# A change to a kernel

A Trainium2 kernel in Tile for eight cores. Each change is traced through the code before it is run; then its result is given, and at the end why.

## The inputs

From the reference program:

~~~python
D_MODEL = 1024
BATCH = 1
SEQ = 256
DEPTH = 2
N_BRANCH = 4
BRANCH_WIDTH = D_MODEL // 4
EPS = 1e-6
CONV_CH = BRANCH_WIDTH
CONV_K = 31
GLA_HEADS = 4
GLA_DV = BRANCH_WIDTH // GLA_HEADS
GLA_DK = GLA_DV // 2
GLA_RANK = 16
GLA_TAU = 16.0
GLA_CHUNK = 64
ATT_HEADS = 4
ATT_KV_HEADS = 2
ATT_HD = BRANCH_WIDTH // ATT_HEADS
ATT_GROUP = ATT_HEADS // ATT_KV_HEADS
WINDOW = 128
ATT_BLOCK = 128
ROPE_THETA = 500000.0
ROPE_DIM = ATT_HD // 4
POOL_WIDTHS = (2, 4, 8, 16)
POOL_GROUP = BRANCH_WIDTH // len(POOL_WIDTHS)
D_FF = 4 * D_MODEL
IN_SPLITS = (
    2 * CONV_CH,
    GLA_HEADS * GLA_DK,
    GLA_HEADS * GLA_DK,
    GLA_HEADS * GLA_DV,
    GLA_HEADS * GLA_DV,
    2 * GLA_RANK,
    ATT_HEADS * ATT_HD,
    ATT_KV_HEADS * ATT_HD,
    ATT_KV_HEADS * ATT_HD,
    len(POOL_WIDTHS) * POOL_GROUP,
    N_BRANCH * D_MODEL,
)
D_IN = int(sum(IN_SPLITS))
IN_OFFSETS = [int(o) for o in np.cumsum(IN_SPLITS)[:-1]]
_first_inputs = setup_float32
~~~

The reference program's inputs, by name, type and shape, before any split over the cores:

~~~text
x: bfloat16 [1, 256, 1024]
norm_mix_g: bfloat16 [2, 1024]
w_in: bfloat16 [2, 1024, 6176]
conv_w: bfloat16 [2, 31, 256]
conv_b: bfloat16 [2, 256]
conv_ln_g: bfloat16 [2, 256]
conv_ln_b: bfloat16 [2, 256]
gla_w_up: bfloat16 [2, 2, 16, 128]
gla_b_up: bfloat16 [2, 2, 128]
gla_norm_g: bfloat16 [2, 256]
attn_sink: bfloat16 [2, 4]
pool_w: bfloat16 [2, 4, 64, 64]
pool_scale: bfloat16 [2, 256]
w_branch: bfloat16 [2, 4, 256, 1024]
w_out: bfloat16 [2, 1024, 1024]
norm_ffn_g: bfloat16 [2, 1024]
w_ffn_up: bfloat16 [2, 1024, 4096]
w_ffn_down: bfloat16 [2, 4096, 1024]
final_norm_g: bfloat16 [1024]
~~~

## The kernel

This version passes the check below. Parts that the changes do not touch are left out, as marked.

~~~python
import numpy as np
# ... lines 2 to 8 stand in the diff
ALU = mybir.AluOpType
AX = mybir.AxisListType
L = 2
T = 256
EPS = 1e-6
RG = [list(range(8))]
EIGHT = ("core_a", "core_b", "hbm")
GCLAMP = 2.0 ** 57
# ... lines 17 to 27 left out
def _tables():
    t = np.arange(T)
    ident = np.eye(128, dtype=np.float32)
    U = np.zeros((2, 128, 2, 4, T), np.float32)
    SM = np.zeros((2, 128, 2, 2, 128), np.float32)
    AM = np.zeros((2, 128, T), np.float32)
    for half in range(2):
        for ch in range(2):
            s = half * 128 + ch * 64
# ... lines 37 to 40 left out
            ub = bwd - bwd[:, s + 32][:, None]
# ... lines 42 to 49 left out
        AM[half] = np.where(np.abs(i[:, None] - t[None, :]) <= 128, 0.0, -1e30)
# ... lines 51 to 64 left out
    PM = np.zeros((128, 64), np.float32)
# ... lines 66 to 68 left out
    REPK = np.zeros((128, 128), np.float32)
    REPQ = np.zeros((128, 2, 128), np.float32)
    for g in range(4):
        for d in range(32):
            REPK[32 + d, g * 32 + d] = 1.0
            REPQ[d, g % 2, g * 32 + d] = 1.0
# ... lines 75 to 81 left out
    CEN = np.zeros((128, 2, 2, 128), np.float32)
    for a in range(2):
        for b in range(2):
            CEN[:, a, b, :] = (np.eye(128) if a == b else 0) - 1.0 / 256
    return dict(
        HT=_bf(np.concatenate([U.reshape(2, 128, 2048), SM.reshape(2, 128, 512), AM], 2)),
        RP=_bf(ROPEH.reshape(2, 128, 768)[:, 64:80]),
        BAND=_bf(BAND).reshape(4, 128, 2 * T),
        SMALL=_bf(np.concatenate([ident, PM, REPK, REPQ.reshape(128, 256), DEL, HMASK, CEN.reshape(128, 512)], 1)),
    )
class InOrder:
    def __init__(self, tc, eng):
        self.tc, self.eng = tc, eng
    def __getattr__(self, name):
        f = getattr(self.eng, name)
        def call(*a, **kw):
            return self.tc.keep_in_program_order(f(*a, **kw))
        return call
def kernel(tc, ins, outs):
    nc = tc.nc
# ... lines 102 to 107 stand in the diff
    half = pid % 2
    kvh = pid // 4
    out = outs[0]
    with (
        tc.sbuf_pool(name="cst", bufs=1) as cst,
# ... lines 113 to 115 left out
        tc.psum_pool(name="ps", bufs=8) as pp,
    ):
        def ps(name):
            return pp.tile([128, 512], F32, name=name, tag="ps")
        gb = {}
        for l in range(L):
            gb["cv", l] = ap.tile([128, 2, T], BF, name=f"g_cv{l}")
            gb["pl", l] = ap.tile([128, 2, T], BF, name=f"g_pl{l}")
            gb["at", l] = ap.tile([128, 4, 128], BF, name=f"g_at{l}")
            gb["gl", l] = ap.tile([128, 4, 128], BF, name=f"g_gl{l}")
            for k in ("mg", "xf", "dn", "xn"):
                gb[k, l] = ap.tile([128, 2, 8, 128], BF, name=f"g_{k}{l}")
            gb["sf", l] = ap.tile([8, T], BF, name=f"g_sf{l}")
            gb["sn", l] = ap.tile([8, 2, 128], BF, name=f"g_sn{l}")
        dst = {}
        for (k, l), t in gb.items():
            if k in ("mg", "xf", "dn", "xn", "sn"):
                for h in range(2):
                    dst[k, l, h] = t[:, h]
            else:
                dst[k, l] = t[:]
        S.preload_act_table_set("natural_log_exp_and_others")
        x0 = cst.tile([128, 2, 1024], BF, name="x0")
        idt = cst.tile([128, 128], BF, name="idt")
        ident = idt[:]
        SP.dma_start(out=idt[:], in_=tab["SMALL"][:, 0:128])
        SP.dma_start(out=x0[:, 0, :], in_=ins["x"][0, 0:128, :])
        S.dma_start(out=x0[:, 1, :], in_=ins["x"][0, 128:256, :])
        gcol = cst.tile([128, 8], BF, name="gcol")
        S.dma_start(out=gcol[:], in_=ins["norm_mix_g"][0].rearrange("(k p) -> p k", p=128))
        small = cst.tile([128, 610 + 2 * T], BF, name="small")
        S.dma_start(out=small[:, 128:610 + 2 * T], in_=tab["SMALL"][:, 128:610 + 2 * T])
        PM = small[:, 128:192]
        REPK = small[:, 192:320]
        REPQ = small[:, 320:576].rearrange("p (c n) -> p c n", c=2)
        DEL = small[:, 576:608]
        HM = small[:, 608:610]
        CEN = small[:, 610:610 + 2 * T].rearrange("p (c d n) -> p c d n", c=2, d=2)
        W = {}
        wA, wG = [], []
        for l in range(L):
# ... lines 157 to 159 left out
            wA.append(t)
            wG.append(wts.tile([128, 8, 4, 128], BF, name=f"wG{l}"))
        def pair(t, c0, stride, n):
            return t[:, :, c0:c0 + 2 * stride].rearrange("p k (a s) -> p k a s", a=2)[:, :, :, 0:n]
        def win_dmas(l, eng):
            w = ins["w_in"][l].rearrange("(k p) n -> p k n", p=128)
            def src(off, stride, n):
                return w[:, :, bass.ds(off, n)], w[:, :, bass.ds(off + stride, n)]
            def ld(dst, off, n):
                eng.dma_start(out=dst, in_=w[:, :, bass.ds(off, n)])
# ... lines 170 to 176 left out
            ld(t[:, :, 288:352], 1312 + 64 * head, 64)
            ld(t[:, :, 352:416], 768 + 64 * head, 64)
            ld(t[:, :, 416:480], 1696 + 64 * kvh, 64)
            ld(t[:, :, 480:544], 1824 + 64 * head, 64)
# ... lines 181 to 187 stand in the diff
        sk = wts.tile([128, L], BF, name="sk")
        gng = wts.tile([128, L, 64], BF, name="gng")
        pw = wts.tile([64, L, 32], BF, name="pw")
        pc_ = wts.tile([32, 2 * L], BF, name="pcv")
# ... lines 192 to 194 left out
        fs = wts.tile([128, 32], F32, name="fs")
        D = wts.tile([128, L, 8, 32], BF, name="D")
        HT = cst.tile([128, 2048 + 512 + 256], BF, name="HT")
        RH = cst.tile([128, 2, 384], BF, name="RH")
        V.memset(RH[64:128, 0, :], 1.0)
        V.memset(RH[64:128, 1, :], 0.0)
        BD = cst.tile([128, 2, T], BF, name="BD")
        U = HT[:, 0:2048].rearrange("p (a b c) -> p a b c", a=2, b=4)
        SM = HT[:, 2048:2560]
        AM = HT[:, 2560:2816]
        V.memset(wup[:], 0.0)
        V.memset(cwb[96:128, :, 224:256], 0.0)
        def small_dmas(eng):
# ... lines 208 to 211 left out
            for d in range(2):
                eng.dma_start(out=wup[64 + 16 * d:80 + 16 * d, :, d * 32:d * 32 + 32], in_=i["gla_w_up"][:, d, :, bass.ds(32 * head, 32)].rearrange("l r k -> r l k"))
            eng.dma_start(out=wup[96:97, :, :].rearrange("o l (d k) -> o l d k", d=2), in_=i["gla_b_up"][:, :, bass.ds(32 * head, 32)].unsqueeze(0))
            eng.dma_start(out=pc_[:, 0:L], in_=i["conv_b"].rearrange("l c -> c l"))
            eng.dma_start(out=sk[:], in_=i["attn_sink"][:, bass.ds(head, 1)].rearrange("l o -> (l o)").partition_broadcast(128))
# ... lines 217 to 236 left out
        def prep_fs2():
            V.tensor_copy(fs[0:32, 4:6], pc_[:, L:2 * L])
            V.tensor_scalar(out=fs[:, 8:16], in0=lng[:].rearrange("p a l j -> p (a l j)"), scalar1=0.5, scalar2=None, op0=ALU.mult)
            V.tensor_copy(fs[:, 16:20], gn[:])
            V.tensor_scalar(out=fs[:, 20:22], in0=gn[:, 0:2], scalar1=0.5, scalar2=None, op0=ALU.mult)
        Y0, BW, wo, wu, wd = [], [], [], [], []
        for l in range(L):
            Y0.append(wts.tile([128, 2, 2, 128], BF, name=f"Y0{l}"))
            BW.append(wts.tile([128, 2, 2, 4, 128], BF, name=f"BW{l}"))
            G.memset(BW[l][:], 0.0)
            wo.append(wts.tile([128, 8, 128], BF, name=f"wo{l}"))
            wu.append(wts.tile([128, 8, 512], BF, name=f"wu{l}"))
            wd.append(wts.tile([128, 4, 1024], BF, name=f"wd{l}"))
        def branch_dmas(l, eng):
            wb = ins["w_branch"][l]
            eng.dma_start(out=Y0[l][:].rearrange("p n j d -> p n (j d)"), in_=wb[0:4:3].rearrange("n (p j) d -> p n (j d)", j=2))
            for p0 in range(0, 128, 16):
                hh = p0 // 32
                eng.dma_start(out=BW[l][p0:p0 + 16, :, p0 // 16 % 2].rearrange("p n j d -> p n (j d)"), in_=wb[1:3, 64 * hh:64 * hh + 64, :].rearrange("n (p j) d -> p n (j d)", j=4))
        def wo_dma(l):
            SP.dma_start(out=wo[l][:], in_=ins["w_out"][l].rearrange("(p k) n -> p k n", k=8))
        def wu_dma(l):
            SP.dma_start(out=wu[l][:], in_=ins["w_ffn_up"][l].rearrange("(k p) n -> p k n", p=128))
        def wd_dma(l):
            SP.dma_start(out=wd[l][:], in_=ins["w_ffn_down"][l].rearrange("(k p) n -> p k n", p=128))
        win_dmas(0, SP)
        ht_dmas(S)
        small_dmas(G)
        gate_dmas(0, SP)
        branch_dmas(0, SP)
        wo_dma(0)
        ones = cst.tile([128, 128], BF, name="ones")
        V.memset(ones[:], 1.0)
        onesm = cst.tile([128, 128], BF, name="onesm")
        V.memset(onesm[:], 1.0 / 256)
        ident2 = cst.tile([128, 128], BF, name="ident2")
        P1 = []
        UB = []
        for l in range(L):
            t = ap.tile([128, T], BF, name=f"P1_{l}")
            V.memset(t[96:128, :], 0.0)
            V.memset(t[96:97, :], 1.0)
            P1.append(t)
            u = ap.tile([128, 264], BF, name=f"UB{l}")
            UB.append(u)
            u0 = ap.tile([32, 296], BF, name=f"U0{l}")
            V.memset(u0[:], 0.0)
            UB.append(u0)
        def rsq(out_t, in_ap, scale, power, name, eps=EPS):
            sh = list(in_ap.shape)
            lt = wk.tile(sh, F32, name=name + "_ln", tag=f"ln{sh[0]}_{sh[1]}")
            S.activation(out=lt[:], in_=in_ap, func=ACT.Ln, scale=scale, bias=eps)
            S.activation(out=out_t, in_=lt[:], func=ACT.Exp, scale=power)
        def sigm(out_ap, in_ap, name, scale=-1.0, bias=0.0):
            sh = list(in_ap.shape)
            n = int(np.prod(sh[1:]))
            e = wk.tile([sh[0], n], F32, name=name + "_e", tag=f"sg{sh[0]}_{n}")
            S.activation(out=e[:], in_=in_ap, func=ACT.Exp, scale=scale, bias=bias)
# ... lines 295 to 301 stand in the diff
            for _ in range(n):
                PE.matmul(w[:, 0:c], lhsT=ident, rhs=src, start=True, stop=True)
        shared = [t[:] for t in gb.values()]
        with tc.collective(replica_groups=RG, shared_outs=shared, sems=len(dst)) as cc:
            sem = {k: s for k, s in zip(dst, cc.sems)}
            def send(key, src, pat, kind="repeat", **sizes):
# ... lines 308 to 310 left out
                inc = cc.remote_dma_broadcast_einops(dst[key], src, remote_sem=sem[key], **kw)
                cc.wait_inc(sem[key], inc, acquire=[dst[key]])
            xo = cst.tile([128, 2, 128], BF, name="xo")
            xg = ap.tile([128, 2, 8, 128], BF, name="xgT0")
            sscol = ap.tile([128, 2], F32, name="sscol0")
            dgx = ap.tile([128, 2, 128], BF, name="dgx")
            rb_ps = ps("rb0")
            for b in range(2):
                sqj = wk.tile([128, 1024], BF, name="sqj", tag="dpl")
                S.activation(out=sqj[:], in_=x0[:, b, :], func=ACT.Square, accum_out=sscol[:, b:b + 1])
            for b in range(2):
                tp = pp.tile([128, 8, 128], BF, name=f"tpx{b}", tag="ps")
                for k in range(8):
                    PE.transpose(tp[:, k, :], x0[:, b, k * 128:(k + 1) * 128], ident)
                V.tensor_tensor(out=xg[:, b], in0=tp[:], in1=gcol[:].unsqueeze(2).to_broadcast([128, 8, 128]), op=ALU.mult)
            for b in range(2):
                V.tensor_scalar(out=dgx[:, b, :], in0=ident, scalar1=sscol[:, b:b + 1], scalar2=None, op0=ALU.mult)
            for b in range(2):
                PE.matmul(rb_ps[:, b * 128:(b + 1) * 128], lhsT=ones[:], rhs=dgx[:, b, :], start=True, stop=True)
            for b in range(2):
                PE.matmul(rb_ps[:, T + b:T + b + 1], lhsT=dgx[:, b, :], rhs=ones[:, 0:1], start=True, stop=True)
            V.tensor_copy(xo[:], x0[:, :, bass.ds(pid * 128, 128)])
            xhl = None
# ... lines 334 to 547 stand in the diff
                    send(("mg", l, h), mg[:, h], "R (p k) f -> S (R p) k f", k=8)
                warm(mg[:, 0], 12, f"wmg{l}")
                mgA, xf = gb["mg", l], gb["xf", l]
                pws = [ps(f"pwo{l}{h}") for h in range(2)]
# ... lines 552 to 557 left out
                xs = wk.tile([128, 2, 128], BF, name=f"xsf{l}", tag="xs")
                sq = wk.tile([128, T], BF, name=f"sqf{l}", tag="sq")
                xm = ap.tile([128, T], F32, name=f"xm{l}")
                for h in range(2):
                    hs = slice(h * 128, h * 128 + 128)
                    for k in range(8):
                        PE.matmul(pws[h][:, 0:128], lhsT=wo[l][:, k, :], rhs=mgA[:, h, k, :], start=False, stop=k == 7)
                    V.tensor_scalar(out=xs[:, h], in0=pws[h][:, 0:128], scalar1=fs[:, 20 + l:21 + l], scalar2=None, op0=ALU.mult)
# ... lines 566 to 571 stand in the diff
                sr = wk.tile([1, T], BF, name=f"srf{l}", tag="sr")
                S.copy(sr[:], pq[0:1, 0:T])
                send(("sf", l), sr[:], "R p f -> S (R p) f")
                a2 = wk.tile([128, 2, 4, 128], BF, name=f"a2{l}", tag="a2")
                for h in range(2):
                    for mp in range(2):
                        pu = ps(f"pu{l}{h}{mp}")
                        for m in range(2):
                            for k in range(8):
                                c = (2 * mp + m) * 128
                                PE.matmul(pu[:, m * 128:m * 128 + 128], lhsT=wu[l][:, k, c:c + 128], rhs=xf[:, h, k, :], start=k == 0, stop=k == 7)
                        ao = a2[:, h, 2 * mp:2 * mp + 2, :].rearrange("p m t -> p (m t)")
                        if mp == 0:
                            rl = wk.tile([128, T], F32, name=f"rl{l}{h}{mp}", tag="rl0")
                            S.activation(out=rl[:], in_=pu[:, 0:T], func=ACT.Relu)
                            S.activation(out=ao, in_=rl[:], func=ACT.Square)
                        else:
                            rl = wk.tile([128, T], BF, name=f"rl{l}{h}{mp}", tag="rl1")
                            V.tensor_scalar(out=rl[:], in0=pu[:, 0:T], scalar1=0.0, scalar2=None, op0=ALU.max)
                            V.tensor_tensor(out=ao, in0=rl[:], in1=rl[:], op=ALU.mult)
# ... lines 592 to 598 stand in the diff
                        ir = wk.tile([128, T], F32, name=f"ir{l}", tag="ir")
                        V.tensor_scalar(out=ir[:], in0=pf[:, 0:T], scalar1=1.0 / 1024, scalar2=EPS, op0=ALU.mult, op1=ALU.add)
                        erow = wk.tile([1, T], F32, name=f"er{l}", tag="er")
                        V.scalar_tensor_tensor(out=erow[:], in0=ir[0:1, :], scalar=128 * EPS, in1=ir[0:1, :], op0=ALU.mult, op1=ALU.mult)
                        yi = wk.tile([128, T], F32, name=f"yi{l}", tag="yi")
                        yhl = wk.tile([128, 2, T], BF, name=f"yhl{l}", tag="yhl")
                        G.tensor_tensor(out=yi[:], in0=xm[:], in1=ir[:], op=ALU.mult)
                        G.tensor_copy(yhl[:, 0], yi[:])
                        G.tensor_tensor(out=yhl[:, 1], in0=yi[:], in1=yhl[:, 0], op=ALU.subtract)
                dpl = wk.tile([128, 2, 1024], BF, name=f"dpl{l}", tag="dpl")
                for h in range(2):
                    for c in range(2):
                        pdn = ps(f"pdn{l}{h}{c}")
                        for k in range(4):
                            PE.matmul(pdn[:], lhsT=a2[:, h, k, :], rhs=wd[l][:, k, c * 512:c * 512 + 512], start=k == 0, stop=k == 3)
                        o = c * 512
                        V.tensor_copy(dpl[:, h, o:o + 256], pdn[:, 0:256])
                        S.copy(dpl[:, h, o + 256:o + 512], pdn[:, 256:512])
                    send(("dn", l, h), dpl[:, h].rearrange("p (s f) -> p s f", s=8), "R p S f -> S p R f", kind="rearrange")
                if l == 0:
                    rr = wk.tile([128, T], F32, name=f"rr{l}", tag="rr")
                    S.activation(out=rr[:], in_=ir[:], func=ACT.Ln)
                    S.activation(out=rr[:], in_=rr[:], func=ACT.Exp, scale=-1.0)
                p8 = [ps(f"p8{l}{h}") for h in range(2)]
                for h in range(2):
                    for i in range(2):
                        PE.matmul(p8[h][:, 0:128], lhsT=ident, rhs=yhl[:, i, h * 128:h * 128 + 128], start=i == 0, stop=False)
                dn, sn, xg = gb["dn", l], gb["sn", l], gb["xn", l]
                xs = wk.tile([128, 2, 128], BF, name=f"xsn{l}", tag="xs")
                sq = wk.tile([128, T], BF, name=f"sqn{l}", tag="sq")
                sr = wk.tile([1, T], BF, name=f"srn{l}", tag="sr")
                for h in range(2):
                    hs = slice(h * 128, h * 128 + 128)
                    for r in range(8):
                        PE.matmul(p8[h][:, 0:128], lhsT=dn[:, h, r, :], rhs=ident, start=False, stop=r == 7)
                    S.activation(out=sq[:, hs], in_=p8[h][:, 0:128], func=ACT.Square)
                    V.tensor_scalar(out=xs[:, h], in0=p8[h][:, 0:128], scalar1=fs[:, 18 + l:19 + l], scalar2=None, op0=ALU.mult)
                    send(("xn", l, h), xs[:, h], "R p f -> S p R f")
                    pq = ps(f"pqn{l}{h}")
                    PE.matmul(pq[0:1, 0:128], lhsT=ones[:, 0:1], rhs=sq[:, hs], start=True, stop=True)
                    V.tensor_tensor(out=sr[:, hs], in0=pq[0:1, 0:128], in1=erow[:, hs], op=ALU.add)
                    send(("sn", l, h), sr[:, hs], "R p f -> S (R p) f")
                    warm(xs[:, h], 4, f"wmn{l}{h}")
                if l + 1 < L:
                    x1 = wk.tile([128, T], F32, name=f"xres{l + 1}", tag="yi")
                    for h in range(2):
                        hs = slice(h * 128, h * 128 + 128)
                        V.tensor_tensor(out=x1[:, hs], in0=p8[h][:, 0:128], in1=rr[:, hs], op=ALU.mult)
# ... lines 647 to 656 stand in the diff
                PE.matmul(pfc[:, 0:1], lhsT=sn[:, b, :], rhs=ones[0:8, 0:1], start=True, stop=True)
                rfc = wk.tile([128, 1], F32, name=f"rfc{b}", tag=f"rfc{b}")
                rsq(rfc[:], pfc[:, 0:1], 1.0 / 1024, -0.5, f"rf{b}", 0.0)
                ot = pp.tile([128, 1024], BF, name=f"ot{b}", tag="ps")
                for k in range(8):
                    PE.transpose(ot[:, k * 128:(k + 1) * 128], xg[:, b, k, :], ident)
                os_ = wk.tile([128, 1024], BF, name=f"os{b}", tag=f"os{b}")
                V.tensor_scalar(out=os_[:, 0:512], in0=ot[:, 0:512], scalar1=rfc[:], scalar2=None, op0=ALU.mult)
                S.activation(out=os_[:, 512:1024], in_=ot[:, 512:1024], func=ACT.Copy, scale=rfc[:])
                SP.dma_start(out=ov[:, b, :], in_=os_[:])
~~~

## The check

Each version is built for the chip and then run in the instruction-level simulator with its race detector on. The run must end, and the outputs must be finite and agree with the reference within bounds. A version can fail by a data race, a semaphore race, a deadlock, NaN or inf, wrong values, a read of memory that it has not written, or a refusal by the build. The simulator fills memory that was never written with NaN and refuses most reads of bytes that still belong to an earlier tile. Tile gives a tile its slot at its first write; tiles of one tag take their slots in the order in which the code first writes them, while other ready work may be reordered; a deadlock over slots is found when the kernel is built.

## Change 1, to the kernel above

~~~diff
--- before.py
+++ after.py
@@ -2,7 +2,7 @@
 import ml_dtypes
 import concourse.bass as bass
 from concourse import mybir
-from concourse.dve_ops import TENSOR_TENSOR_REDUCE_ADD_MAX
+from concourse.dve_ops import TENSOR_MUL_SAT, TENSOR_TENSOR_REDUCE_ADD_MAX
 BF = mybir.dt.bfloat16
 F32 = mybir.dt.float32
 ACT = mybir.ActivationFunctionType
@@ -102,6 +102,7 @@
     V, G, PE = nc.vector, nc.gpsimd, nc.tensor
     SP = InOrder(tc, nc.sync)
     S = InOrder(tc, nc.scalar)
+    Vo, PEo = InOrder(tc, V), InOrder(tc, PE)
     tab = {k: nc.inline_tensor(v, name="tab_" + k) for k, v in _tables().items()}
     pid = nc.partition_id()
     head = pid // 2
@@ -181,7 +182,7 @@
             ld(t[:, :, 544:608], 1024 + 64 * head, 64)
         def gate_dmas(l, eng):
             w = ins["w_in"][l].rearrange("(k p) n -> p k n", p=128)
-            for n in (0, 3, 2, 1):
+            for n in (2, 3, 0, 1):
                 eng.dma_start(out=wG[l][:, :, n, :], in_=w[:, :, bass.ds(2080 + 1024 * n + 128 * pid, 128)])
         wup = wts.tile([128, L, 64], BF, name="wup")
         wupt = wts.tile([128, L, 32], BF, name="wupt")
@@ -295,7 +296,7 @@
             S.activation(out=e[:], in_=e[:], func=ACT.Ln, bias=1.0)
             S.activation(out=out_ap, in_=e[:], func=ACT.Exp, scale=-1.0)
         def touch(dst, src):
-            V.tensor_copy(dst, src)
+            G.tensor_copy(dst, src)
         def warm(src, n, name):
             w = ps(name)
             c = src.shape[1]
@@ -334,214 +335,251 @@
             V.tensor_scalar(out=ident2[:], in0=ident, scalar1=2.0, scalar2=None, op0=ALU.mult)
             for l in range(L):
                 wa, wg = wA[l], wG[l]
+                xflat = xg[:].rearrange("p h k t -> p (h k t)")
+                p1, p2 = ps(f"p1_{l}"), ps(f"p2_{l}")
+                def p12(p, c0, c1, h):
+                    for k in range(8):
+                        PEo.matmul(p[0:c1 - c0, h * 128:h * 128 + 128], lhsT=wa[:, k, c0:c1], rhs=xg[:, h, k, :], start=k == 0, stop=k == 7)
+                if l == 1:
+                    p12(p1, 0, 96, 0)
+                    p12(p2, 96, 224, 0)
+                    sn = gb["sn", 0]
+                    rb_ps = ps(f"rb{l}")
+                    PEo.matmul(rb_ps[:, 0:T], lhsT=ones[0:8, :], rhs=sn[:].rearrange("p h t -> p (h t)"), start=True, stop=True)
+                    for b in range(2):
+                        PEo.matmul(rb_ps[:, T + b:T + b + 1], lhsT=sn[:, b, :], rhs=ones[0:8, 0:1], start=True, stop=True)
+                    p12(p1, 0, 96, 1)
+                    p12(p2, 96, 224, 1)
+                else:
+                    for p, c0, c1 in ((p1, 0, 96), (p2, 96, 224)):
+                        for k in range(8):
+                            PEo.matmul(p[0:c1 - c0, 0:T], lhsT=wa[:, k, c0:c1], rhs=xg[:, :, k, :], start=k == 0, stop=k == 7)
                 rbt = wk.tile([128, 258], F32, name=f"rbt{l}", tag="rbt")
                 rsq(rbt[:], rb_ps[:, 0:258], 1.0 / 1024, -0.5, f"rb{l}", EPS if l == 0 else 0.0)
                 rbc = rbt[:, 0:T]
                 rcol = rbt[:, T:258]
-                xflat = xg[:].rearrange("p h k t -> p (h k t)")
                 if l == 1:
                     touch(wG[1][0:1, 0, 0, 0:1], rbt[0:1, 0:1])
                     gate_dmas(1, SP)
                     wo_dma(1)
                 gt = wk.tile([128, 4, T], F32, name=f"gt{l}", tag="gt")
                 xs_ = wk.tile([128, 8, T], BF, name=f"xsc{l}", tag="dpl")
-                for k in range(8):
+                pgs = {}
+                def xscale(k):
                     G.tensor_tensor(out=xs_[:, k, :].rearrange("p (h t) -> p h t", h=2), in0=xg[:, :, k, :], in1=rbc.rearrange("p (h t) -> p h t", h=2), op=ALU.mult)
-                pgs = {}
                 def gate_mm(n):
                     if n % 2 == 0:
                         pgs[n // 2] = ps(f"pg{l}_{n}")
                     o = (n % 2) * T
                     for k in range(8):
-                        PE.matmul(pgs[n // 2][:, o:o + T], lhsT=wg[:, k, n, :], rhs=xs_[:, k, :], start=k == 0, stop=k == 7)
+                        PEo.matmul(pgs[n // 2][:, o:o + T], lhsT=wg[:, k, n, :], rhs=xs_[:, k, :], start=k == 0, stop=k == 7)
                 def gate_th(a):
                     S.activation(out=gt[:, a:a + 2, :].rearrange("p n t -> p (n t)"), in_=pgs[a // 2][:], func=ACT.Tanh, scale=0.5)
-                p1 = ps(f"p1_{l}")
-                for k in range(8):
-                    PE.matmul(p1[0:96, 0:T], lhsT=wa[:, k, 0:96], rhs=xg[:, :, k, :], start=k == 0, stop=k == 7)
+                cs = wk.tile([32, T], BF, name=f"cs{l}", tag="cs")
+                Vo.custom_op(TENSOR_MUL_SAT, out=cs[:], in0=p1[0:32, 0:T], in1=rbc[0:32, :], s0=3e38, s1=-44.0)
                 P1s = P1[l]
-                V.tensor_tensor(out=P1s[0:96, :], in0=p1[0:96, 0:T], in1=rbc[0:96, :], op=ALU.mult)
-                cs = wk.tile([32, T], BF, name=f"cs{l}", tag="cs")
-                V.tensor_scalar(out=cs[:], in0=P1s[0:32, :], scalar1=-44.0, scalar2=None, op0=ALU.max)
-                p2 = ps(f"p2_{l}")
-                for k in range(8):
-                    PE.matmul(p2[:, 0:T], lhsT=wa[:, k, 96:224], rhs=xg[:, :, k, :], start=k == 0, stop=k == 7)
+                Vo.tensor_tensor(out=P1s[0:96, :], in0=p1[0:96, 0:T], in1=rbc[0:96, :], op=ALU.mult)
                 sg = wk.tile([32, T], BF, name=f"csg{l}", tag="csg")
                 sigm(sg[:], cs[:], f"cs{l}")
                 P2s = wk.tile([128, 384], BF, name=f"P2s{l}", tag="P2s")
-                V.tensor_tensor(out=P2s[:, 0:T], in0=p2[:, 0:T], in1=rbc, op=ALU.mult)
+                Vo.tensor_tensor(out=P2s[:, 0:T], in0=p2[:, 0:T], in1=rbc, op=ALU.mult)
+                p3 = ps(f"p3_{l}")
+                for k in range(8):
+                    PEo.matmul(p3[:, 0:128], lhsT=wa[:, k, 224:352], rhs=xflat[:, bass.ds(half * 1024 + k * 128, 128)], start=k == 0, stop=k == 7)
                 pz = ps(f"pz{l}")
                 for b in range(2):
-                    PE.matmul(pz[:, b * 64:(b + 1) * 64], lhsT=P1s[64:128, b * 128:(b + 1) * 128], rhs=wup[64:128, l, :], start=True, stop=True)
+                    PEo.matmul(pz[:, b * 64:(b + 1) * 64], lhsT=P1s[64:128, b * 128:(b + 1) * 128], rhs=wup[64:128, l, :], start=True, stop=True)
                 zn = wk.tile([128, 128], F32, name=f"zn{l}", tag="zn")
-                V.tensor_scalar(out=zn[:], in0=pz[:, 0:128], scalar1=-1.0, scalar2=44.0, op0=ALU.mult, op1=ALU.min)
+                Vo.tensor_scalar(out=zn[:], in0=pz[:, 0:128], scalar1=-1.0, scalar2=44.0, op0=ALU.mult, op1=ALU.min)
                 za = wk.tile([128, 128], F32, name=f"za{l}", tag="za")
                 S.activation(out=za[:], in_=zn[:], func=ACT.Exp)
                 S.activation(out=za[:], in_=za[:], func=ACT.Ln, bias=1.0)
-                p3 = ps(f"p3_{l}")
-                for k in range(8):
-                    PE.matmul(p3[:, 0:128], lhsT=wa[:, k, 224:352], rhs=xflat[:, bass.ds(half * 1024 + k * 128, 128)], start=k == 0, stop=k == 7)
+                S.preload_act_table_set("exp_and_others")
+                Vo.tensor_tensor(out=P2s[:, T:384], in0=p3[:, 0:128], in1=rbt[:, bass.ds(half * 128, 128)], op=ALU.mult)
+                pn = ps(f"pn{l}")
+                def natural(b):
+                    for k in range(8):
+                        PEo.matmul(pn[:, b * T:(b + 1) * T], lhsT=xg[:, b, k, :], rhs=wa[:, k, 352:608], start=k == 0, stop=k == 7)
+                vS = wk.tile([128, 2, 192], BF, name=f"vS{l}", tag="vS")
+                natural(0)
+                S.activation(out=vS[:, 0, :], in_=pn[:, 0:192], func=ACT.Copy, scale=rcol[:, 0:1])
+                for k in range(3):
+                    xscale(k)
                 u0, ub = UB[2 * l + 1], UB[2 * l]
-                V.tensor_tensor(out=u0[:, 15:15 + T], in0=P2s[0:32, 0:T], in1=sg[:], op=ALU.mult)
-                V.tensor_tensor(out=P2s[:, T:384], in0=p3[:, 0:128], in1=rbt[:, bass.ds(half * 128, 128)], op=ALU.mult)
+                Vo.tensor_tensor(out=u0[:, 15:15 + T], in0=P2s[0:32, 0:T], in1=sg[:], op=ALU.mult)
+                psu = ps(f"psu{l}")
+                for g in range(4):
+                    PEo.matmul(psu[32 * g:32 * g + 32, 0:264], lhsT=ident[0:32, 0:32], rhs=u0[:, 8 * g:8 * g + 264], start=True, stop=True)
                 lg = wk.tile([128, 2, 64], BF, name=f"lg{l}", tag="lg")
-                V.scalar_tensor_tensor(out=lg[:].rearrange("p b n -> p (b n)"), in0=pz[:, 0:128], scalar=-1.0, in1=za[:], op0=ALU.mult, op1=ALU.max)
+                Vo.scalar_tensor_tensor(out=lg[:].rearrange("p b n -> p (b n)"), in0=pz[:, 0:128], scalar=-1.0, in1=za[:], op0=ALU.mult, op1=ALU.max)
+                Vo.tensor_copy(ub[:], psu[:, 0:264])
                 if l == 0:
                     prep_D()
                     prep_fs()
-                psu = ps(f"psu{l}")
-                for g in range(4):
-                    PE.matmul(psu[32 * g:32 * g + 32, 0:264], lhsT=ident[0:32, 0:32], rhs=u0[:, 8 * g:8 * g + 264], start=True, stop=True)
-                V.tensor_copy(ub[:], psu[:, 0:264])
                 pa = ps(f"pa{l}")
-                PE.matmul(pa[64:128, 0:384], lhsT=PM[64:128, :], rhs=P2s[64:128, :], start=True, stop=True)
-                pr = ps(f"pr{l}")
-                for k in range(8):
-                    PE.matmul(pr[:, 0:64], lhsT=xflat[:, bass.ds(half * 1024 + k * 128, 128)], rhs=wa[:, k, 544:608], start=k == 0, stop=k == 7)
+                PEo.matmul(pa[64:128, 0:384], lhsT=PM[64:128, :], rhs=P2s[64:128, :], start=True, stop=True)
+                kq0 = wk.tile([128, 384], BF, name=f"kq0{l}", tag="kq0")
+                G.tensor_tensor(out=kq0[64:128, :], in0=P2s[64:128, :], in1=RH[64:128, 0, :], op=ALU.mult)
+                kq1 = wk.tile([128, 384], BF, name=f"kq1{l}", tag="kq1")
+                Vo.tensor_tensor(out=kq1[64:128, :], in0=pa[64:128, 0:384], in1=RH[64:128, 1, :], op=ALU.mult)
+                Vo.tensor_tensor(out=kq1[64:128, :], in0=kq1[64:128, :], in1=kq0[64:128, :], op=ALU.add)
                 pD = ps(f"pD{l}")
                 for g in range(4):
                     for b in range(2):
-                        PE.matmul(pD[32 * g:32 * g + 32, 0:T], lhsT=lg[:, b, (g // 2) * 32:(g // 2) * 32 + 32], rhs=U[:, b, g, :], start=b == 0, stop=b == 1)
+                        PEo.matmul(pD[32 * g:32 * g + 32, 0:T], lhsT=lg[:, b, (g // 2) * 32:(g // 2) * 32 + 32], rhs=U[:, b, g, :], start=b == 0, stop=b == 1)
                 pk = ps(f"pk{l}")
-                PE.matmul(pk[:, 0:T], lhsT=REPK[32:64, :], rhs=P1s[32:64, :], start=True, stop=True)
+                PEo.matmul(pk[:, 0:T], lhsT=REPK[32:64, :], rhs=P1s[32:64, :], start=True, stop=True)
                 pq_ = ps(f"pqd{l}")
                 for c in range(2):
-                    PE.matmul(pq_[:, c * 64:c * 64 + 64], lhsT=REPQ[0:32, c, :], rhs=P2s[0:32, T + c * 64:T + c * 64 + 64], start=True, stop=True)
-                kq0 = wk.tile([128, 384], BF, name=f"kq0{l}", tag="kq0")
-                V.tensor_tensor(out=kq0[64:128, :], in0=P2s[64:128, :], in1=RH[64:128, 0, :], op=ALU.mult)
-                kq1 = wk.tile([128, 384], BF, name=f"kq1{l}", tag="kq1")
-                V.tensor_tensor(out=kq1[64:128, :], in0=pa[64:128, 0:384], in1=RH[64:128, 1, :], op=ALU.mult)
-                V.tensor_tensor(out=kq1[64:128, :], in0=kq1[64:128, :], in1=kq0[64:128, :], op=ALU.add)
+                    PEo.matmul(pq_[:, c * 64:c * 64 + 64], lhsT=REPQ[0:32, c, :], rhs=P2s[0:32, T + c * 64:T + c * 64 + 64], start=True, stop=True)
+                pc = ps(f"pc{l}")
+                for m in range(8):
+                    PEo.matmul(pc[0:32, 0:T], lhsT=D[:, l, m, :], rhs=ub[:, m:m + T], start=m == 0, stop=m == 7)
+                for k in range(3, 8):
+                    xscale(k)
                 Ek = wk.tile([128, T], F32, name=f"Ek{l}", tag="Ek")
                 S.activation(out=Ek[:], in_=pD[:, 0:T], func=ACT.Exp, scale=1.0 / 16)
                 Eq = wk.tile([128, 128], F32, name=f"Eq{l}", tag="Eq")
                 S.activation(out=Eq[:], in_=pD[:, bass.ds(half * 128, 128)], func=ACT.Exp, scale=-1.0 / 16, bias=float(-0.5 * np.log(32.0)))
-                pc = ps(f"pc{l}")
-                for m in range(8):
-                    PE.matmul(pc[0:32, 0:T], lhsT=D[:, l, m, :], rhs=ub[:, m:m + T], start=m == 0, stop=m == 7)
-                pS = ps(f"pS{l}")
-                PE.matmul(pS[:, 0:T], lhsT=kq1[64:128, T:384], rhs=kq1[64:128, 0:T], start=True, stop=True)
-                kd = wk.tile([128, T], BF, name=f"kd{l}", tag="kd")
-                V.scalar_tensor_tensor(out=kd[:], in0=Ek[:], scalar=GCLAMP, in1=pk[:, 0:T], op0=ALU.min, op1=ALU.mult)
-                qd = wk.tile([128, 128], BF, name=f"qd{l}", tag="qd")
-                V.scalar_tensor_tensor(out=qd[:], in0=Eq[:], scalar=GCLAMP, in1=pq_[:, 0:128], op0=ALU.min, op1=ALU.mult)
-                mx = wk.tile([128, 8], F32, name=f"mx{l}", tag="mx")
-                sm = wk.tile([128, T], F32, name=f"sm{l}", tag="sm")
-                V.custom_op(TENSOR_TENSOR_REDUCE_ADD_MAX, out=sm[:], in0=pS[:, 0:T], in1=AM[:], s0=-3e38, s1=1.0, accum_out=mx[:, 0:1])
-                V.tensor_scalar(out=mx[:, 1:2], in0=mx[:, 0:1], scalar1=-0.125, scalar2=fs[:, l:l + 1], op0=ALU.mult, op1=ALU.min)
                 cpl = wk.tile([32, T], BF, name=f"cpl{l}", tag="cpl")
                 S.activation(out=cpl[:], in_=pc[0:32, 0:T], func=ACT.Identity, bias=fs[0:32, 6 + l:7 + l])
                 send(("cv", l), cpl[:], "R (p j) f -> S (R p) j f", j=2)
-                touch(wu[l][0:1, 0, 0:1], cpl[0:1, 0:1])
-                wu_dma(l)
+                if l == 0:
+                    touch(wu[l][0:1, 0, 0:1], cpl[0:1, 0:1])
+                    wu_dma(l)
+                else:
+                    touch(BW[l][0:1, 0, 0, 0, 0:1], cpl[0:1, 0:1])
+                    branch_dmas(l, SP)
+                pS = ps(f"pS{l}")
+                PEo.matmul(pS[:, 0:T], lhsT=kq1[64:128, T:384], rhs=kq1[64:128, 0:T], start=True, stop=True)
+                kd = wk.tile([128, T], BF, name=f"kd{l}", tag="kd")
+                Vo.scalar_tensor_tensor(out=kd[:], in0=Ek[:], scalar=GCLAMP, in1=pk[:, 0:T], op0=ALU.min, op1=ALU.mult)
+                qd = wk.tile([128, 128], BF, name=f"qd{l}", tag="qd")
+                Vo.scalar_tensor_tensor(out=qd[:], in0=Eq[:], scalar=GCLAMP, in1=pq_[:, 0:128], op0=ALU.min, op1=ALU.mult)
+                mx = wk.tile([128, 8], F32, name=f"mx{l}", tag="mx")
+                sm = wk.tile([128, T], F32, name=f"sm{l}", tag="sm")
+                Vo.custom_op(TENSOR_TENSOR_REDUCE_ADD_MAX, out=sm[:], in0=pS[:, 0:T], in1=AM[:], s0=-3e38, s1=1.0, accum_out=mx[:, 0:1])
+                Vo.tensor_scalar(out=mx[:, 1:2], in0=mx[:, 0:1], scalar1=-0.125, scalar2=fs[:, l:l + 1], op0=ALU.mult, op1=ALU.min)
+                pe = wk.tile([128, T], BF, name=f"pe{l}", tag="pe")
+                S.activation(out=pe[:], in_=sm[:], func=ACT.Exp, scale=0.125, bias=mx[:, 1:2], accum_out=mx[:, 2:3])
+                S.activation(out=mx[:, 3:4], in_=mx[:, 1:2], func=ACT.Exp, bias=fs[:, 2 + l:3 + l])
                 gM = wk.tile([128, 2, 2, 128], BF, name=f"gM{l}", tag="gM")
                 for d in range(2):
                     gS = ps(f"gS{l}{d}")
                     for b in range(2):
-                        PE.matmul(gS[:, b * 128:b * 128 + 128], lhsT=kd[64 * d:64 * d + 64, b * 128:(b + 1) * 128], rhs=qd[64 * d:64 * d + 64, :], start=True, stop=True)
-                    V.tensor_tensor(out=gM[:, d].rearrange("p a c -> p (a c)"), in0=gS[:, 0:T], in1=SM[:, d * T:(d + 1) * T], op=ALU.mult)
-                vS = wk.tile([128, 2, 192], BF, name=f"vS{l}", tag="vS")
-                pe = wk.tile([128, T], BF, name=f"pe{l}", tag="pe")
+                        PEo.matmul(gS[:, b * 128:b * 128 + 128], lhsT=kd[64 * d:64 * d + 64, b * 128:(b + 1) * 128], rhs=qd[64 * d:64 * d + 64, :], start=True, stop=True)
+                    Vo.tensor_tensor(out=gM[:, d].rearrange("p a c -> p (a c)"), in0=gS[:, 0:T], in1=SM[:, d * T:(d + 1) * T], op=ALU.mult)
+                natural(1)
+                S.activation(out=vS[:, 1, :], in_=pn[:, T:T + 192], func=ACT.Copy, scale=rcol[:, 1:2])
+                Vo.tensor_tensor(out=mx[:, 4:5], in0=mx[:, 2:3], in1=mx[:, 3:4], op=ALU.add)
+                Vo.reciprocal(mx[:, 5:6], mx[:, 4:5])
+                dg = wk.tile([128, 128], BF, name=f"dg{l}", tag="dg")
+                Vo.tensor_scalar(out=dg[:], in0=ident, scalar1=mx[:, 5:6], scalar2=None, op0=ALU.mult)
                 grs = wk.tile([128, 64], F32, name=f"grs{l}", tag="grs")
                 gsg = wk.tile([128, 64], F32, name=f"gsg{l}", tag="gsg")
-                V.tensor_scalar(out=grs[:], in0=pr[:, 0:64], scalar1=rbt[:, bass.ds(half + T, 1)], scalar2=-44.0, op0=ALU.mult, op1=ALU.max)
-                S.activation(out=pe[:], in_=sm[:], func=ACT.Exp, scale=0.125, bias=mx[:, 1:2], accum_out=mx[:, 2:3])
-                S.activation(out=mx[:, 3:4], in_=mx[:, 1:2], func=ACT.Exp, bias=fs[:, 2 + l:3 + l])
-                sigm(gsg[:], grs[:], f"gr{l}")
+                Vo.tensor_scalar(out=grs[:], in0=pn[:, bass.ds(half * T + 192, 64)], scalar1=rbt[:, bass.ds(half + T, 1)], scalar2=0.5, op0=ALU.mult, op1=ALU.mult)
+                S.activation(out=gsg[:], in_=grs[:], func=ACT.Tanh)
                 G.tensor_tensor(out=grs[:], in0=grs[:], in1=gng[:, l, :], op=ALU.mult)
                 G.tensor_tensor(out=gsg[:], in0=gsg[:], in1=grs[:], op=ALU.mult)
-                for b in range(2):
-                    pn = ps(f"pn{l}{b}")
-                    for k in range(8):
-                        PE.matmul(pn[:, 0:192], lhsT=xg[:, b, k, :], rhs=wa[:, k, 352:544], start=k == 0, stop=k == 7)
-                    S.activation(out=vS[:, b, :], in_=pn[:, 0:192], func=ACT.Copy, scale=rcol[:, b:b + 1])
-                V.tensor_tensor(out=mx[:, 4:5], in0=mx[:, 2:3], in1=mx[:, 3:4], op=ALU.add)
-                V.reciprocal(mx[:, 5:6], mx[:, 4:5])
-                dg = wk.tile([128, 128], BF, name=f"dg{l}", tag="dg")
-                V.tensor_scalar(out=dg[:], in0=ident, scalar1=mx[:, 5:6], scalar2=None, op0=ALU.mult)
-                pT = ps(f"pT{l}")
-                for b in range(2):
-                    PE.matmul(pT[:, b * 128:(b + 1) * 128], lhsT=pe[:, b * 128:(b + 1) * 128], rhs=dg[:], start=True, stop=True)
-                pTs = wk.tile([128, 2, 128], BF, name=f"pTs{l}", tag="pTs")
-                V.tensor_copy(pTs[:].rearrange("p b n -> p (b n)"), pT[:, 0:T])
+                G.tensor_tensor(out=gsg[:], in0=gsg[:], in1=grs[:], op=ALU.add)
                 go = ps(f"go{l}")
                 for i, (b, d) in enumerate(((0, 0), (0, 1), (1, 0), (1, 1))):
-                    PE.matmul(go[:, 0:64], lhsT=gM[:, d, b, :], rhs=vS[:, b, 0:64], start=i == 0, stop=i == 3)
+                    PEo.matmul(go[:, 0:64], lhsT=gM[:, d, b, :], rhs=vS[:, b, 0:64], start=i == 0, stop=i == 3)
                 oj = wk.tile([128, 64], F32, name=f"oj{l}", tag="oj")
-                S.activation(out=oj[:], in_=go[:, 0:64], func=ACT.Square, accum_out=mx[:, 6:7])
-                rsq(mx[:, 7:8], mx[:, 6:7], 1.0 / 64, -0.5, f"go{l}")
-                yb = wk.tile([128, 64], BF, name=f"yb{l}", tag="yb")
-                V.scalar_tensor_tensor(out=yb[:], in0=go[:, 0:64], scalar=mx[:, 7:8], in1=gsg[:], op0=ALU.mult, op1=ALU.mult)
+                S.activation(out=oj[:], in_=go[:, 0:64], func=ACT.Square, scale=0.125, accum_out=mx[:, 6:7])
+                G.tensor_scalar(out=mx[:, 7:8], in0=mx[:, 6:7], scalar1=EPS, scalar2=-0.5, op0=ALU.add, op1=ALU.pow)
                 cv = gb["cv", l]
                 yc = ps(f"yc{l}")
                 for j in range(2):
                     for i in range(2):
-                        PE.matmul(yc[:, j * T:(j + 1) * T], lhsT=CEN[:, i, j, :], rhs=cv[:, i, :], start=i == 0, stop=i == 1)
+                        PEo.matmul(yc[:, j * T:(j + 1) * T], lhsT=CEN[:, i, j, :], rhs=cv[:, i, :], start=i == 0, stop=i == 1)
                 y2 = wk.tile([128, 2, T], BF, name=f"y2{l}", tag="y2")
                 S.activation(out=y2[:].rearrange("p a b -> p (a b)"), in_=yc[:], func=ACT.Square)
+                ycs = wk.tile([128, 2, T], BF, name=f"ycs{l}", tag="ycs")
+                S.copy(ycs[:].rearrange("p a b -> p (a b)"), yc[:])
+                pT = ps(f"pT{l}")
+                for b in range(2):
+                    PEo.matmul(pT[:, b * 128:(b + 1) * 128], lhsT=pe[:, b * 128:(b + 1) * 128], rhs=dg[:], start=True, stop=True)
+                pTs = wk.tile([128, 2, 128], BF, name=f"pTs{l}", tag="pTs")
+                Vo.tensor_copy(pTs[:].rearrange("p b n -> p (b n)"), pT[:, 0:T])
                 pd = ps(f"pd{l}")
                 for b in range(2):
-                    PE.matmul(pd[0:64, 0:T], lhsT=vS[:, b, 128:192], rhs=BD[:, b, :], start=b == 0, stop=b == 1)
+                    PEo.matmul(pd[0:64, 0:T], lhsT=vS[:, b, 128:192], rhs=BD[:, b, :], start=b == 0, stop=b == 1)
                 dS = wk.tile([64, T], BF, name=f"dS{l}", tag="dS")
-                V.tensor_copy(dS[:], pd[0:64, 0:T])
+                Vo.tensor_copy(dS[:], pd[0:64, 0:T])
                 po = ps(f"po{l}")
                 for b in range(2):
-                    PE.matmul(po[0:64, 0:128], lhsT=vS[:, b, 64:128], rhs=pTs[:, b, :], start=b == 0, stop=b == 1)
+                    PEo.matmul(po[0:64, 0:128], lhsT=vS[:, b, 64:128], rhs=pTs[:, b, :], start=b == 0, stop=b == 1)
+                yb = wk.tile([128, 64], BF, name=f"yb{l}", tag="yb")
+                Vo.scalar_tensor_tensor(out=yb[:], in0=go[:, 0:64], scalar=mx[:, 7:8], in1=gsg[:], op0=ALU.mult, op1=ALU.mult)
                 apl = wk.tile([64, 128], BF, name=f"apl{l}", tag="apl")
-                V.tensor_copy(apl[:], po[0:64, 0:128])
+                Vo.tensor_copy(apl[:], po[0:64, 0:128])
                 send(("at", l), apl[:], "R (p j) f -> S (R p) j f", j=4)
+                pv = ps(f"pv{l}")
+                for b in range(2):
+                    for j in range(2):
+                        PEo.matmul(pv[:, b:b + 1], lhsT=y2[:, j, b * 128:(b + 1) * 128], rhs=onesm[:, 0:1], start=j == 0, stop=j == 1)
+                vc = wk.tile([128, 4], F32, name=f"vc{l}", tag="vc")
+                rc = wk.tile([128, 2], BF, name=f"rc{l}", tag="rc")
+                Vo.tensor_copy(vc[:, 0:2], pv[:, 0:2])
+                G.tensor_scalar(out=rc[:], in0=vc[:, 0:2], scalar1=EPS, scalar2=-0.5, op0=ALU.add, op1=ALU.pow)
                 yt = pp.tile([128, 1024], BF, name=f"yt{l}", tag="ps")
-                PE.transpose(yt[0:64, 0:128], yb[:], ident)
+                PEo.transpose(yt[0:64, 0:128], yb[:], ident)
                 gpl = wk.tile([64, 128], BF, name=f"gpl{l}", tag="gpl")
-                V.tensor_copy(gpl[:], yt[0:64, 0:128])
+                Vo.tensor_copy(gpl[:], yt[0:64, 0:128])
                 send(("gl", l), gpl[:], "R (p j) f -> S (R p) j f", j=4)
                 py = ps(f"py{l}")
-                PE.matmul(py[0:32, 0:T], lhsT=pw[:, l, :], rhs=dS[:], start=True, stop=True)
+                PEo.matmul(py[0:32, 0:T], lhsT=pw[:, l, :], rhs=dS[:], start=True, stop=True)
                 if l == 0:
                     prep_fs2()
                 ppl = wk.tile([32, T], BF, name=f"ppl{l}", tag="ppl")
-                V.tensor_scalar(out=ppl[:], in0=py[0:32, 0:T], scalar1=fs[0:32, 4 + l:5 + l], scalar2=None, op0=ALU.mult)
+                Vo.tensor_scalar(out=ppl[:], in0=py[0:32, 0:T], scalar1=fs[0:32, 4 + l:5 + l], scalar2=None, op0=ALU.mult)
                 send(("pl", l), ppl[:], "R (p j) f -> S (R p) j f", j=2)
-                touch(wd[l][0:1, 0, 0:1], gpl[0:1, 0:1])
-                wd_dma(l)
-                pv = ps(f"pv{l}")
+                if l == 0:
+                    touch(wd[l][0:1, 0, 0:1], gpl[0:1, 0:1])
+                    wd_dma(l)
+                else:
+                    touch(wu[l][0:1, 0, 0:1], gpl[0:1, 0:1])
+                    wu_dma(l)
+                gate_mm(2)
+                rsp = ps(f"rsp{l}")
+                for b in range(2):
+                    PEo.matmul(rsp[:, b * 128:(b + 1) * 128], lhsT=rc[:, b:b + 1].to_broadcast([128, 128]), rhs=ident, start=True, stop=True)
+                gate_mm(3)
+                gate_th(2)
+                yt_ = wk.tile([128, 2, T], BF, name=f"yt_{l}", tag="yt_")
+                ya = wk.tile([128, 2, T], BF, name=f"ya{l}", tag="ya")
+                sys_ = []
                 for j in range(2):
-                    PE.matmul(pv[:, 0:T], lhsT=onesm[:], rhs=y2[:, j, :], start=j == 0, stop=j == 1)
-                rs = wk.tile([128, T], F32, name=f"rs{l}", tag="rs")
-                rsq(rs[:], pv[:, 0:T], 1.0, -0.5, f"rs{l}")
-                S.preload_act_table_set("exp_and_others")
+                    sc, bi = fs[:, 8 + 2 * l + j:9 + 2 * l + j], fs[:, 12 + 2 * l + j:13 + 2 * l + j]
+                    Vo.tensor_tensor(out=yt_[:, j, :], in0=ycs[:, j, :], in1=rsp[:, 0:T], op=ALU.mult)
+                    sy = wk.tile([128, T], F32, name=f"sy{l}{j}", tag=f"sy{j}")
+                    S.activation(out=sy[:], in_=yt_[:, j, :], func=ACT.Tanh, scale=sc, bias=bi)
+                    Vo.tensor_scalar(out=ya[:, j, :], in0=yt_[:, j, :], scalar1=sc, scalar2=bi, op0=ALU.mult, op1=ALU.add)
+                    sys_.append(sy)
+                for j in range(2):
+                    Vo.scalar_tensor_tensor(out=ya[:, j, :], in0=sys_[j][:], scalar=1.0, in1=ya[:, j, :], op0=ALU.add, op1=ALU.mult)
                 gate_mm(0)
                 gate_mm(1)
-                yt_ = wk.tile([128, 2, T], BF, name=f"yt_{l}", tag="yt_")
-                V.tensor_tensor(out=yt_[:], in0=yc[:].rearrange("p (j t) -> p j t", j=2), in1=rs[:].unsqueeze(1).to_broadcast([128, 2, T]), op=ALU.mult)
-                for j in range(2):
-                    V.tensor_scalar(out=yt_[:, j, :], in0=yt_[:, j, :], scalar1=fs[:, 8 + 2 * l + j:9 + 2 * l + j], scalar2=fs[:, 12 + 2 * l + j:13 + 2 * l + j], op0=ALU.mult, op1=ALU.add)
                 gate_th(0)
-                sy = wk.tile([128, 2, T], F32, name=f"sy{l}", tag="sy")
-                S.activation(out=sy[:].rearrange("p a b -> p (a b)"), in_=yt_[:].rearrange("p a b -> p (a b)"), func=ACT.Tanh)
-                ya = wk.tile([128, 2, T], BF, name=f"ya{l}", tag="ya")
-                V.scalar_tensor_tensor(out=ya[:], in0=sy[:], scalar=1.0, in1=yt_[:], op0=ALU.add, op1=ALU.mult)
-                gate_mm(2)
-                gate_mm(3)
-                gate_th(2)
                 S.preload_act_table_set("natural_log_exp_and_others")
                 tms = []
-                for n, key in ((2, "at"), (3, "pl"), (1, "gl"), (0, "cv")):
+                for n, key in ((2, "at"), (3, "pl"), (0, "cv"), (1, "gl")):
                     pb = ps(f"pb{l}_{n}")
                     if n in (0, 3):
                         src = ya if n == 0 else gb[key, l]
                         for j in range(2):
-                            PE.matmul(pb[:, 0:T], lhsT=Y0[l][:, n // 3, j, :], rhs=src[:, j, :], start=j == 0, stop=j == 1)
+                            PEo.matmul(pb[:, 0:T], lhsT=Y0[l][:, n // 3, j, :], rhs=src[:, j, :], start=j == 0, stop=j == 1)
                     else:
                         src = gb[key, l]
                         for a in range(2):
                             for j in range(4):
-                                PE.matmul(pb[:, a * 128:(a + 1) * 128], lhsT=BW[l][:, n - 1, a, j, :], rhs=src[:, j, :], start=j == 0, stop=j == 3)
+                                PEo.matmul(pb[:, a * 128:(a + 1) * 128], lhsT=BW[l][:, n - 1, a, j, :], rhs=src[:, j, :], start=j == 0, stop=j == 3)
                     tm = wk.tile([128, T], F32, name=f"tm{l}{n}", tag=f"tm{n}")
-                    V.scalar_tensor_tensor(out=tm[:], in0=gt[:, n, :], scalar=1.0, in1=pb[:, 0:T], op0=ALU.add, op1=ALU.mult)
+                    Vo.scalar_tensor_tensor(out=tm[:], in0=gt[:, n, :], scalar=1.0, in1=pb[:, 0:T], op0=ALU.add, op1=ALU.mult)
                     tms.append(tm)
                     if len(tms) in (2, 3):
-                        G.tensor_tensor(out=tms[-1][:], in0=tms[-1][:], in1=tms[-2][:], op=ALU.add)
+                        (G if len(tms) == 2 else Vo).tensor_tensor(out=tms[-1][:], in0=tms[-1][:], in1=tms[-2][:], op=ALU.add)
                 mg = wk.tile([128, 2, 128], BF, name=f"mg{l}", tag="mg")
                 for h in range(2):
                     V.tensor_tensor(out=mg[:, h], in0=tms[-1][:, h * 128:h * 128 + 128], in1=tms[-2][:, h * 128:h * 128 + 128], op=ALU.add)
@@ -566,6 +604,9 @@
                     send(("xf", l, h), xs[:, h], "R p f -> S p R f")
                     S.activation(out=sq[:, hs], in_=pws[h][:, 0:128], func=ACT.Square, scale=0.5)
                     V.tensor_scalar(out=xm[:, hs], in0=pws[h][:, 0:128], scalar1=0.5, scalar2=None, op0=ALU.mult)
+                if l == 1:
+                    touch(wd[l][0:1, 0, 0:1], xs[0:1, 1, 0:1])
+                    wd_dma(l)
                 warm(xs[:, 0], 3, f"wmf{l}")
                 pq = ps(f"pqf{l}")
                 PE.matmul(pq[0:1, 0:T], lhsT=ones[:, 0:1], rhs=sq[:], start=True, stop=True)
@@ -592,7 +633,6 @@
                         if l == 0 and h == 0 and mp == 0:
                             touch(wA[1][0:1, 0, 0:1], a2[0:1, 0, 0, 0:1])
                             win_dmas(1, SP)
-                            branch_dmas(1, SP)
                     if h == 0:
                         pf = ps(f"pf{l}")
                         PE.matmul(pf[:, 0:T], lhsT=ones[0:8, :], rhs=gb["sf", l][:], start=True, stop=True)
@@ -647,10 +687,6 @@
                     xhl = wk.tile([128, 2, T], BF, name=f"xhl{l + 1}", tag="xhl")
                     V.tensor_copy(xhl[:, 0], x1[:])
                     V.tensor_tensor(out=xhl[:, 1], in0=x1[:], in1=xhl[:, 0], op=ALU.subtract)
-                    rb_ps = ps(f"rb{l + 1}")
-                    PE.matmul(rb_ps[:, 0:T], lhsT=ones[0:8, :], rhs=sn[:].rearrange("p h t -> p (h t)"), start=True, stop=True)
-                    for b in range(2):
-                        PE.matmul(rb_ps[:, T + b:T + b + 1], lhsT=sn[:, b, :], rhs=ones[0:8, 0:1], start=True, stop=True)
             ov = out[0].rearrange("(b p) d -> p b d", p=128)
             for b in range(2):
                 pfc = ps(f"pfc{b}")
~~~

### Trace

1. Hunks in order.
 - Import of TENSOR_MUL_SAT.
 - New wrappers `Vo` and `PEo` that pin program order on VectorE and TensorE.
 - `gate_dmas` loads the four wG slices in order 2, 3, 0, 1.
 - `touch` moves from V to G.
 - Layer body: p1/p2 and rb matmuls reordered, with layer 1 split by halves; cs by a fused op; pn merged into one bank with `pr`; silu of the GLA gate by Tanh; two rsqrt by `pow` on G; variance as columns pv, vc, rc, rsp; ycs copy; sy split into tags sy0 and sy1; merge order 2, 3, 0, 1; the exp table set loaded earlier; weight DMAs for layer 1 moved.
 - wd DMA for layer 1 placed after the xs sends.
 - `branch_dmas(1, SP)` removed from layer 0.
 - rb matmuls removed from the end of layer 0.

2. Layer-1 names. Are `xg`, `sn` and `rb_ps` defined? At l=0, `rb_ps` is `ps("rb0")`, written before the loop. At l=1, `sn = gb["sn", 0]`, and `xg` was set by `dn, sn, xg = gb["dn", l], gb["sn", l], gb["xn", l]` with l=0. `xflat` now stands before p3. The removed rb block is reproduced with the same operands.

3. p1 and p2 halves. At l=1, `p12(p1, 0, 96, 0)` fills columns 0:128 with eight matmuls, k=0 start and k=7 stop; later `p12(p1, 0, 96, 1)` fills 128:256 with a new start. By the Trainium skill's PSUM page, a first_mm matmul clears the bits of the whole bank on the written quadrants, but not the data. The first group has finished by then, so its sums stay. p2 has 224-96 = 128 rows, which fits. rb writes 0:256, 256 and 257, each group finished before the next.

4. pn. natural(0) writes columns 0:256 with wa columns 352:608; natural(1) writes 256:512. One bank holds exactly 512 fp32. vS reads 0:192 and 256:448, as before (352:544). The gate columns 544:608 land at offset 192. `pn[:, bass.ds(half * T + 192, 64)]` is 192:256 or 448:512, inside the bank. Can the ScalarE read of columns 0:192 collide with natural(1) writing, or with the VectorE read? They are accesses of one tile in one bank, which the framework orders by bank. natural(1) stands before grs in the code, so both halves are written at that read.

5. Gate arithmetic. grs = r/2. gsg = tanh(r/2). G then forms grs·gng, gsg·that, and adds that: (r/2)·gng·(1+tanh(r/2)) = r·sigmoid(r)·gng, the former value. The G write of grs after the Tanh read is a tracked WAR.

6. GLA norm. Square with scale 0.125 gives x²/64 and accum_out is the mean; `scalar1=EPS, scalar2=-0.5, op0=ALU.add, op1=ALU.pow` gives the inverse root of mean plus EPS. Old: scale 1/64, bias EPS, power -0.5. The same. Operands mx[:, 6:7] and mx[:, 7:8] are SBUF, so G may touch them. Whether GpSimd takes `pow` the Trainium skill does not say; this remains a build risk.

7. Conv norm. pv[:, b] sums y2[:, j, block b] over 128 channels and two j, times 1/256: the variance per token on partitions. G cannot read PSUM, and `Vo.tensor_copy(vc[:, 0:2], pv[:, 0:2])` moves it first. rsp = lhsT.T @ ident with lhsT[k, m] = rc[k], so rsp[m, n] = rc[n], for tokens b·128+n: the broadcast row needed. rc in bf16 costs up to about 0.2-0.4 % on one factor, of the same kind as the rounding of yt_ to bf16.

8. Affine and silu. fs[:, 8:16] is half the gain and bias. Tanh takes scale=sc, bias=bi; ya = yt_·sc+bi; then (sy+1)·ya. The same function as before. `prep_fs2` writes those columns at l=0 before the reads in the code. Both sy tiles are live at once; they have tags sy0 and sy1, so no slot wait even with one buffer.

9. cs. The old value is max(P1s, -44); the new one is a fused product with s0=3e38 and s1=-44. The op's body is not printed; the arguments fit a product bounded above by 3e38 and below by -44. One input is in PSUM and one in SBUF, within the rule of at most one PSUM tensor input.

10. Table sets. ScalarE order is rsq (Ln, Exp), sigm (Exp, Ln, Exp), za (Exp, Ln), then `S.preload_act_table_set("exp_and_others")`. What follows is Copy, Exp, Identity, Tanh, Square and copy; no printed Ln follows until the natural-log preload. The rsq calls for go and rs, which used Ln, are gone. The bodies of prep_D and prep_fs are left out.

11. Does pinning PE, V and S to program order close a cycle? Data reads point backwards in code. For example psu needs u0, which needs sg, which needs cs; pc needs ub, which needs psu; pT needs dg, which needs pe. Yc needs cv from all cores, and every core sends cv before its yc. Only slots could close a cycle.

12. The ps tag has eight slots. First writes run p1, p2, (rb at l=1), p3, pz, pn, psu, pa, pD, pk, pq_, pc, pS, gS0, gS1, go, yc, pT, pd, po, pv, yt, py, pg, rsp, pg, pb.
 - At psu (early): pz waits for lg, which needs no later PE work; pn is held until grs.
 - At pS (middle): the only tile whose readers need later PE work is pn. pD is freed by Ek and Eq; pk and pq_ by kd and qd, which stand before the read of pS.
 - At po: go waits for yb, behind pTs and dS in Vo, needing pT and pd, both written earlier. At most go, yc, pT, pd and po are held.
 - At the end: rsp is freed by two yt_ products, pg by Tanh, each pb by its tm.
 Five at most, so no slot cycle.

13. wk tags. "dpl" keeps its order sqj, sqj, xs_, dpl; xs_ is last read in gate_mm(1), before dpl is written. All eight xscale(k), k=0..2 then 3..7, precede gate_mm(2). New ycs is 1 KiB per partition, and rs with its log tile is gone, so the pool does not grow.

14. DMAs and touch. All touch sources (rbt, cpl, gpl, a2, xs) are SBUF, legal for G. At l=1 the SP order is gate, wo, branch, wu, wd; Y0 and BW come before pb in code, wu before pu, wd before pdn. BW's zero blocks come from the unchanged G.memset; the touched element [0,0,0,0,0] is overwritten by the p0=0 DMA. At l=0, wu and wd still load, and branch_dmas(0) runs at the top. wG slices all load, whatever the order.

15. Merge. tms order at, pl, cv, gl; G adds the second, Vo the third, mg adds the fourth: all four terms counted once. gt[:, 2:4] and gt[:, 0:2] come before them.

16. Weighing. No fault follows. The riskiest access is the shared pn bank with its dynamic read, closed by natural(1) standing before grs and by bank-level ordering. Unseen are the op body of TENSOR_MUL_SAT and `pow` on G. Forecast: the version passes.

Verdict before the run: it passes the check (chance of passing: 77 in 100).

### Result

The version was refused by the build.

~~~text
AssertionError: tensor_scalar on nc.gpsimd: op0=add and op1=pow must each be one of bypass, add, subtract, mult, max, min, is_equal, is_gt, is_ge, is_le, is_lt, the Pool engine's TENSOR_SCALAR op set (neuron-cc: NCC_IXCG966 "Instruction engine check failed (Pool)"; a bit-vector op pair is a Vector-engine-only form there, NCC_IBIR766). not_equal and the bit-vector ops run on nc.vector.tensor_scalar; divide, pow, mod and abs_max on neither engine's tensor_scalar
~~~

## Trying a fix

Step 6 left `pow` on G open. The message refuses `op0=add`, `op1=pow` there, on VectorE too; `mx[:, 7:8]` and `rc` both use it. A repair supplies both roots by `rsq` on ScalarE, with Ln's table set loaded after `gsg`'s Tanh and Tanh's set restored after `rc`.

~~~diff
--- before.py
+++ after.py
@@ -488,5 +488,6 @@
                 oj = wk.tile([128, 64], F32, name=f"oj{l}", tag="oj")
                 S.activation(out=oj[:], in_=go[:, 0:64], func=ACT.Square, scale=0.125, accum_out=mx[:, 6:7])
-                G.tensor_scalar(out=mx[:, 7:8], in0=mx[:, 6:7], scalar1=EPS, scalar2=-0.5, op0=ALU.add, op1=ALU.pow)
+                S.preload_act_table_set("natural_log_exp_and_others")
+                rsq(mx[:, 7:8], mx[:, 6:7], 1.0, -0.5, f"go{l}")
                 cv = gb["cv", l]
                 yc = ps(f"yc{l}")
@@ -520,8 +521,7 @@
                     for j in range(2):
                         PEo.matmul(pv[:, b:b + 1], lhsT=y2[:, j, b * 128:(b + 1) * 128], rhs=onesm[:, 0:1], start=j == 0, stop=j == 1)
-                vc = wk.tile([128, 4], F32, name=f"vc{l}", tag="vc")
                 rc = wk.tile([128, 2], BF, name=f"rc{l}", tag="rc")
-                Vo.tensor_copy(vc[:, 0:2], pv[:, 0:2])
-                G.tensor_scalar(out=rc[:], in0=vc[:, 0:2], scalar1=EPS, scalar2=-0.5, op0=ALU.add, op1=ALU.pow)
+                rsq(rc[:], pv[:, 0:2], 1.0, -0.5, f"rs{l}")
+                S.preload_act_table_set("exp_and_others")
                 yt = pp.tile([128, 1024], BF, name=f"yt{l}", tag="ps")
                 PEo.transpose(yt[0:64, 0:128], yb[:], ident)
~~~

No printed `pow` remains. `rsq` computes the same roots: scale 1.0 suits the mean from the 0.125-scaled Square and the 1/256-weighted variance. ScalarE may read `pv` in PSUM, so `vc` goes. In pinned order `y2` precedes `pv`, and `rc` precedes the Tanh of the gates, so no cycle appears. The new log tile holds 8 bytes of data per partition. The broadcast `rc` as `lhsT`, the unseen body of `TENSOR_MUL_SAT` and two more table loads per layer remain risks. Chance of passing: 77 in 100.

The patched version passed the check.

The run confirms that no refusal is left and that the `rsq` results pass within the bounds; the patched version was not run on a chip. The patch cures the fault and keeps the rest of change 1. It gives up the move of the two inverse roots off ScalarE and the unbroken stretch under the exp table set. The one passing run does not show separately that each added table preload was needed.

## Why change 1 failed

The deciding rule comes from the build: each op of a Pool `tensor_scalar` must be in its listed set, and VectorE's `tensor_scalar` lacks the power as well, so moving the lines there would not help. Before the change both places took the root through `rsq`, a Ln and then an Exp on ScalarE, and asked no `tensor_scalar` for a power.

On a chip. The build refuses this version, so no program exists and nothing reaches a chip.

The trace in hindsight. Step 6 named the risk but left it open. Step 7 met the second such line and checked that G reads SBUF and what the bf16 rounding of `rc` costs, but not the op. Step 16 then ranked the `pn` bank as the riskiest access and wrote "No fault follows", though it listed `pow` on G among the unseen things. The forecast thus took it, without support, that a Pool `tensor_scalar` accepts `pow`.

The printed code could have raised the weight. All other printed `tensor_scalar` calls sit on V or Vo with mult, add, max or min, and G's `tensor_tensor` calls use mult, add or subtract. No `pow` stands in the printed lines of the old kernel. These lines are thus the first printed use of `pow` and the first printed `tensor_scalar` on G, though the exact op set stands only in the message.

Step 12's "Five at most" is too low: when `pc` is first written, `pn`, `pa`, `pD`, `pk` and `pq_` may all still be held, which makes six with `pc`. Six still fit the eight slots, and the patched version passed.

To carry over. When a change moves an inverse root onto GpSimd, check each op of the `tensor_scalar` pair against the Pool set; `pow` is in neither engine's `tensor_scalar`, while Ln and Exp on ScalarE give the same root as long as a table set that holds each function is active when it runs.
